# A change to a kernel

A Trainium2 kernel in raw Bass. Each change is traced through the code before it is run; then its result is given, and at the end why.

## The inputs

From the reference program:

~~~python
D_MODEL = 1024
BATCH = 1
SEQ = 512
DEPTH = 2
N_MIXERS = 2
SSM_GROUP = 16
SSM_GROUPS = D_MODEL // SSM_GROUP
SSM_STATE = 64
CONV_WIDTH = 3
FFN_HIDDEN = ((8 * D_MODEL + 3 * 256 - 1) // (3 * 256)) * 256
N_SSM_LAYERS = (DEPTH + 1) // 2
N_CONV_LAYERS = DEPTH // 2
RMS_EPS = 1e-6
DT_MIN = 1e-3
DT_MAX = 1e-1
N_ATTN_LAYERS = (DEPTH + 1) // 2
N_HGRN_LAYERS = DEPTH // 2
ATTN_HEAD_DIM = 64
ATTN_HEADS = D_MODEL // ATTN_HEAD_DIM
DILATED_PATTERNS = ((128, 1), (512, 4), (2048, 16))
N_GROUPS = len(DILATED_PATTERNS)
ROPE_THETA = 10000.0
HGRN_EXPAND = 128
HGRN_HEADS = D_MODEL // HGRN_EXPAND
HGRN_DK = HGRN_EXPAND
HGRN_DV = D_MODEL // HGRN_HEADS
HGRN_CHUNK = 64
D_FF = 4 * D_MODEL
LN_EPS = 1e-5
DEEPNORM_ALPHA = (2 * DEPTH) ** 0.25
DEEPNORM_BETA = (8 * DEPTH) ** -0.25
F32 = jnp.float32
_drawn_inputs = setup_inputs
def setup_inputs(seed=0):
    out = dict(first_inputs(seed))
    for name, value in second_inputs(seed + 1).items():
        if name != "x":
            out[name + "_2"] = value
    return out
def setup_inputs(seed=0):
    import zlib
    import numpy as np
    out = dict(_drawn_inputs(seed))
    spreads = {}
    factors = {'norm1_g': 4.498,
     'norm2_g': 6.319,
     'b_ada': 2.91,
     'ssm_a_re': 64.0,
     'ssm_a_im': 47.384,
     'ssm_log_step': 55.64,
     'ssm_b_re': 64.0,
     'ssm_b_im': 64.0,
     'ssm_c_re': 64.0,
     'ssm_c_im': 64.0,
     'final_g': 2.819,
     'hgrn_norm_g_2': 24.077,
     'lb_logits_2': 8.0}
    for name, (base, spread) in spreads.items():
        noise = np.random.default_rng([zlib.crc32(name.encode()), seed]).standard_normal(out[name].shape)
        drawn = base * np.exp(spread * noise) if base else spread * noise
        out[name] = __import__('jax').numpy.asarray(drawn.astype(out[name].dtype))
    for name, factor in factors.items():
        out[name] = (out[name] * factor).astype(out[name].dtype)
    return out
~~~

## The kernel

This version passes the check below. Parts that the changes do not touch are left out, as marked.

~~~python
import itertools
import math
from contextlib import ExitStack
import numpy as np
from concourse import mybir
from concourse.alu_op_type import AluOpType as ALU
F32 = mybir.dt.float32
F32R = mybir.dt.float32r
BF16 = mybir.dt.bfloat16
I32 = mybir.dt.int32
ACT = mybir.ActivationFunctionType
AX = mybir.AxisListType
# ... lines 13 to 15 left out
KT = D // P
HALF = 4 * 512
# ... lines 18 to 34 left out
P_FFN_B = P_CONVO + 2
P_ATTN = P_FFN_B + 17
P_ATTNO = P_ATTN + 24
# ... lines 38 to 53 left out
LAST = {1: P_FFN_A - 1, 2: P_CONV - 1, 3: P_FFN_B - 1, 4: P_ATTN - 1, 5: P_FFN_C - 1, 6: P_HGRN - 1, 7: P_FFN_D - 1, 8: N_PAIRS - 1}
# ... lines 55 to 61 left out
    before = 0 if n == 1 else 10 + 12 * (n - 2)
# ... lines 63 to 67 left out
    before = 0 if n == 1 else 7 + 9 * (n - 2)
# ... lines 69 to 75 left out
def half_width(p):
    if P_CONV <= p < P_CONVO:
        return (4 * 384, 4 * 384)
    if P_ATTN <= p < P_ATTNO:
        return (4 * 384, 4 * 384)
    if P_HGRN <= p < P_HGRNO:
        return (2048, 2048) if p in (P_HGRN, P_HGRNO - 1) else (1024, 1024)
    if p in (P_FFN_A + 15, P_FFN_A + 16, P_FFN_B + 15, P_FFN_B + 16):
        return (2048, 1024)
    return (2048, 2048)
def build(nc, xT, xU, cT, cC, adap, adaw, bada, norms, s5a, s5bc, s5d, wstream, convw, lnp, hgn, lbl,
          rot, masks, hmask, consts, jsel, gsel, out):
    with ExitStack() as ctx:
        masks = masks.bitcast(BF16)
        def sem(name):
            return ctx.enter_context(nc.semaphore(name))
# ... lines 92 to 111 left out
        raw = sb("raw", [P, 2, HALF])
# ... lines 113 to 135 left out
        ct = sb("ct", [P, 2 * T], c=s5)
        GS = sb("GS", [P, P + 8], c=s5)
        ABg = sb("ABg", [P, 8, 16], c=s5)
        JS = sb("JS", [1, 8, P], c=s5)
        prm = sb("prm", [P, 24, 32], c=s5)
        AP_ = sb("AP_", [P, 2, 9, 32], c=s5)
        QP = sb("QP", [P, 2, 8, 32], c=s5)
        AB_f = sb("AB_f", [P, 2, KT], c=s5)
        FT = sb("FT", [P, 2, 4, P], c=s5)
        Kf = sb("Kf", [P, 8, 64], c=s5)
        u_s = sb("u_s", [P, 2, T], c=s5)
        U_s = sb("U_s", [P, 2, 8, NC_S5], c=s5)
        rt = sb("rt", [P, 2, 4 * NC_S5], c=s5)
        Xin = sb("Xin", [P, 2, 4, NC_S5 + 1], c=s5)
        Yi = sb("Yi", [P, 8, 4, 16], c=s5)
        yv = sb("yv", [P, T], c=s5)
        s5.close()
        Hh = sb("Hh", [P, KT, T], F32R)
        Hl = sb("Hl", [P, KT, T], F32R)
        ws = ExitStack()
        Wh = sb("Wh", [P, 2, 2 * HALF], F32R, c=ws)
        Wl = sb("Wl", [P, 2, 2 * HALF], F32R, c=ws)
        ws.close()
        WhA, WlA, QKb = [], [], []
        for w, name in ((WhA, "WhA"), (WlA, "WlA")):
            for s in range(2):
                w.append(sb(name + str(s), [P, 8 * 384], F32R))
                QKb.append(sb(name + "_QK" + str(s), [P, 2, T]))
        tmp = sb("tmp", [P, 4, T])
        nv = sb("nv", [P, 3, T])
        mu = sb("mu", [P, T])
        SQA = nv[:, 1, :]
        at = ExitStack()
        ROT = tmp[:, 2:4, :]
        MK = sb("MK", [P, 4, 512], BF16, c=at)
        QK = sb("QK", [P, 6, T], c=at)
        V0 = sb("V0", [P, 6, P], c=at)
        V12 = sb("V12", [P, 4, 2 * P], c=at)
        QKT = ([QKb[x // 2][:, x % 2, :] for x in range(6)], [QK[:, x, :] for x in range(6)])
        swp = (mu, Rn)
        Pr = (nv[:, 0, :], nv[:, 1, :])
        PT = (nv[:, 2, :], sq[:, 0, :])
        V0T = sq[:, 1, :]
        sm = sb("sm", [P, 2, 4], c=at)
        at.close()
        hg = ExitStack()
        HM = sb("HM", [P, 4, P], c=hg)
        RST = sb("RST", [P, T], c=hg)
        HQ, HKD, HKE, HS0, HS1 = (sb(n, [P, T], c=hg) for n in ("HQ", "HKD", "HKE", "HS0", "HS1"))
        Hq = (HQ, sq[:, 1, :])
        Hkd = (HKD, tmp[:, 1, :])
        Hke = (HKE, tmp[:, 2, :])
        Hf = (HS1, nv[:, 0, :])
        Hb = (HS0, tmp[:, 0, :])
        Heb = (tmp[:, 3, :], nv[:, 2, :])
        Hemb = (mu, nv[:, 1, :])
        HkT = (HS0, mu)
        Ham = (HS1, tmp[:, 0, :])
        Hv = (nv[:, 0, :], nv[:, 2, :])
        Hln = (nv[:, 1, :], HS0)
        Hr = (Rn, HS1)
        Hon = tmp[:, 3, :]
        HV = sb("HV", [P, 4, 256], c=hg)
        SS = sb("SS", [P, 7, P], c=hg)
        hg.close()
        cv = ExitStack()
        CVb = sb("CVb", [P, 2 + T], c=cv)
        adab = sb("adab", [P, 2, HALF], c=cv)
        c_act2 = sb("c_act2", [P, D], c=cv)
        bada2 = sb("bada2", [P, 80], c=cv)
        cv.close()
        consts_in = sem("consts_in")
        s5a_in, bc_in, c_in, cst_in = sem("s5a_in"), sem("bc_in"), sem("c_in"), sem("cst_in")
        land_in = [sem("land_in" + str(i)) for i in range(4)]
        ada_pe, rho_done = sem("ada_pe"), sem("rho_done")
        x_in = sem("x_in")
        xu_in, xu2_in = sem("xu_in"), sem("xu2_in")
        late_in = sem("late_in")
        raw_in = [sem("raw_in0"), sem("raw_in1")]
        ada2_in = [sem("ada2_in0"), sem("ada2_in1")]
# ... lines 216 to 221 stand in the diff
        out_done = sem("out_done")
        v_ord = sem("v_ord")
        a_ord = sem("a_ord")
        nm_x = sem("nm_x")
        nm_sq = sem("nm_sq")
        nm_sa = sem("nm_sa")
        nm_mm = sem("nm_mm")
        nm_xs = sem("nm_xs")
        nm_mean = sem("nm_mean")
        nm_v = sem("nm_v")
        nm_r0 = sem("nm_r0")
        nm_t = sem("nm_t")
        nm_h = sem("nm_h")
        nm_l = sem("nm_l")
        nm_xb = sem("nm_xb")
        nm_m2, nm_ctr, nm_y = sem("nm_m2"), sem("nm_ctr"), sem("nm_y")
        acc_half = sem("acc_half")
        class Order:
            def __init__(self, eng, s):
                self.eng, self.s, self.n = eng, s, 0
            def step(self, ins):
                ins.then_inc(self.s, 1)
                self.n += 1
            def sync(self):
                self.eng.wait_ge(self.s, self.n)
            def link(self, ins):
                self.step(ins)
                self.sync()
        s5_s = {n: sem("s5_" + n) for n in (
            "fir", "mods", "cact", "ab", "sel", "rn", "ru", "abu", "tab", "e", "f", "tr", "ftc", "kx", "kf", "inc",
            "xin", "inter", "yi", "y", "gh", "gl", "xr", "us", "xu", "u", "f1", "row", "col", "rnp", "bb", "nc", "prm_a", "prm_v", "rot1")}
        lb_diff, lb_done = sem("lb_diff"), sem("lb_done")
        hid_t = sem("hid_t")
        hid_f = sem("hid_f")
        hid_h = sem("hid_h")
        hid_l = sem("hid_l")
        at_s = {n: sem("at_" + n) for n in (
            "swap",
            "qf",
            "swf",
            "qk",
            "v0t",
            "v0x",
            "v0",
            "v",
            "s",
            "max",
            "p",
            "pn",
            "pt",
            "ptc",
            "o",
            "otl")}
        def by_block(a, f):
            return a[:, 256 * f:256 * f + 256].rearrange("p (b r n) -> p r b n", b=4, r=2)
        def by_class2(a, f):
            return a[:, 256 * f:256 * f + 256].rearrange("p (r b n) -> p r b n", r=2, b=4)
        def w_part(w, wa, p, h, n):
            if P_ATTN <= p < P_ATTNO:
                return wa[p % 2][:, h * n:(h + 1) * n]
            return w[:, p % 2, h * HALF:h * HALF + n]
        def w_high(p, h, n):
            return w_part(Wh, WhA, p, h, n)
        def w_low(p, h, n):
            return w_part(Wl, WlA, p, h, n)
        def attn_bank(un, i):
            return (11 * un + i) % 4
        hg_s = {n: sem("hg_" + n) for n in (
            "sf",
            "f",
            "k1",
            "ln",
            "b",
            "bd",
            "ex",
            "sg",
            "qd",
            "ke",
            "kd",
            "v",
# ... lines 302 to 338 left out
        def _(sp):
# ... lines 340 to 343 left out
            for a in range(2):
                sp.dma_start(raw[:, a, :], adap[a]).then_inc(raw_in[a], 16)
# ... lines 346 to 351 left out
            for a in range(6, N_ADA_PE):
                sp.wait_ge(ada_pe, a - 5)
                sp.dma_start(raw[:, a % 2, :], adap[a]).then_inc(raw_in[a % 2], 16)
# ... lines 355 to 358 left out
            def load(p, widths):
                for h in range(2):
                    if isinstance(p, int) and p == 0:
                        sp.wait_ge(ada_pe, N_ADA_PE - 1 + h)
                    else:
                        sp.wait_ge(split_l, 2 * p - 1 + h)
                    sp.dma_start(raw[:, h, 0:widths[h]], wstream[p][:, h * HALF:h * HALF + widths[h]]).then_inc(raw_in[h], 16)
            def load_run(first, end):
                with sp.Fori(0, end - first) as i:
                    load(first + i, half_width(first))
            def load_swiglu(first):
                load_run(first, first + 15)
                load(first + 15, half_width(first + 15))
                load(first + 16, half_width(first + 16))
            load(0, half_width(0))
# ... lines 374 to 378 left out
            load(P_ATTN, half_width(P_ATTN))
            load(P_ATTN + 1, half_width(P_ATTN + 1))
# ... lines 381 to 383 left out
            load_run(P_ATTN + 2, P_ATTNO)
# ... lines 385 to 389 left out
            load(P_HGRN, half_width(P_HGRN))
# ... lines 391 to 402 left out
        def _(pe):
# ... lines 404 to 420 left out
            for k in range(N_ADA_PE):
# ... lines 422 to 431 left out
                else:
                    pe.wait_ge(raw_in[k % 2], 16 if k < 2 else 32)
                    w = raw[:, k % 2, :]
# ... lines 435 to 520 left out
            def wait_pair(p):
                pe.wait_ge(split_l, 2 * p + 2)
# ... lines 523 to 657 left out
            def attn_k_half(m, k, h):
# ... lines 659 to 661 left out
                mm(o, WhA[P_ATTN % 2][:, c0:c0 + P], hl, start=k == 0, stop=False)
                mm(o, WlA[P_ATTN % 2][:, c0:c0 + P], hh, start=False, stop=False)
                return mm(o, WhA[P_ATTN % 2][:, c0:c0 + P], hh, start=False, stop=k == KT - 1)
            def attn_tile(un, i):
                p, m = P_ATTN + 3 * un + i // 3, i % 3
                if m == 0:
                    pe.wait_ge(split_l, 2 * p + 2)
# ... lines 669 to 672 left out
            def attn_values(un, i):
                p = P_ATTN + 3 * un + 2
# ... lines 675 to 699 left out
            def scores(un, r):
                if r == 0:
                    pe.wait_ge(at_s["qk"], 6 * (un + 1))
                    if un == 0:
                        pe.wait_ge(late_in, 16 * 6)
                        pe.wait_ge(free_act, P_ATTN)
                        pe.wait_ge(free_dve, P_ATTN)
# ... lines 707 to 743 left out
            for un in range(8):
                if un == 0:
                    wait_pair(P_ATTN)
# ... lines 747 to 876 left out
            def unit_fill(un):
                fp, qp, vp = hgrn_parts(un)
                def fill(i):
                    if i == 0:
                        pe.wait_ge(split_l, 2 * vp[0] + 2)
# ... lines 882 to 889 left out
                    elif i == 4:
                        pe.wait_ge(split_l, 2 * fp[0] + 2)
                        pe.wait_ge(hg_s["st"], 2 * un)
                        hg_tile(fp, 0, 0, range(4))
                    else:
                        hg_tile(fp, 0, 0, range(4, KT), 1)
                        hg_tile(fp, 1, 1, range(KT), 3)
                        pe.wait_ge(split_l, 2 * qp[0] + 2)
# ... lines 898 to 902 left out
            def last_fill(i):
                fp, qp, vp = hgrn_parts(3)
                if i == 0:
                    pe.wait_ge(split_l, 2 * fp[0] + 2)
# ... lines 907 to 909 left out
                elif i == 4:
                    pe.wait_ge(split_l, 2 * qp[0] + 2)
# ... lines 912 to 925 left out
            def out_fill(i):
                if i == 0:
                    pe.wait_ge(split_l, 2 * P_HGRNO + 2)
# ... lines 929 to 958 left out
        def _(act):
# ... lines 960 to 978 left out
            def split(p, widths):
                s = p % 2
                for h in range(2):
# ... lines 982 to 984 left out
                    nc.scalar.copy(w_high(p, h, widths[h]), raw[:, h, 0:widths[h]]).then_inc(split_h, 1)
            def split_half(p, h):
# ... lines 987 to 991 left out
                w = half_width(p)[h]
                nc.scalar.copy(w_high(p, h, w), raw[:, h, 0:w]).then_inc(split_h, 1)
            SECOND = {2: P_CONV + 1, 5: P_FFN_C + 1, 7: P_FFN_D + 1}
            def ahead(p):
                if p + 1 in SECOND.values():
                    split_half(p + 1, 1)
                elif p + 1 < N_PAIRS:
                    split(p + 1, half_width(p + 1))
            def normed(n, h, ks, shift):
                c = half(h)
                for k in ks:
                    act.wait_ge(nm_t, normed_done(n, k, h))
                    if shift is None:
                        nc.scalar.copy(class_half(Hh[:, k, :], h), X[:, k, c].rearrange("p (n r) -> p n r", r=4)).then_inc(nm_h, 1)
                        continue
                    t = tmp[:, k % 4, c]
                    if n == 8:
                        if h and k >= 4:
                            t = centred(0)[:, k - 4, :]
                        A(X[:, k, c], t, ACT.Identity, bias=shift(k), scale=LNP[:, 6, k:k + 1]).then_inc(nm_l, 1)
                        continue
                    A(Hh[:, k, c], t, ACT.Identity, bias=shift(k)).then_inc(nm_h, 1)
                    if n in LN_INDEX:
                        A(X[:, k, c], t, ACT.Identity, bias=shift(k)).then_inc(nm_xb, 1)
            def norm(n, shift=None):
# ... lines 1017 to 1022 left out
                normed(n, 0, (0, 1), shift)
                squares(n, (4, 5), 1)
                normed(n, 0, (2, 3), shift)
                squares(n, (6, 7), 1)
                normed(n, 0, (4, 5), shift)
                if n == 4:
                    split_half(P_ATTN + 1, 0)
                    rsqrt_estimate(n, 1)
                    normed(n, 0, (6, 7), shift)
                    split_half(P_ATTN + 1, 1)
                else:
                    normed(n, 0, (6, 7), shift)
# ... lines 1035 to 1040 left out
                normed(n, 1, range(KT - 2 if n == 8 else KT), shift)
# ... lines 1042 to 1088 left out
            for t in range(KT):
# ... lines 1090 to 1103 left out
                if t == KT - 2:
                    split(0, half_width(0))
            act.wait_ge(s5_s["gl"], KT)
            for j in range(4):
# ... lines 1108 to 1123 left out
                if j < 3:
                    act.wait_ge(hid_t, 2 * j + 2)
                    act.sem_inc(free_act, 1)
# ... lines 1127 to 1136 left out
            normed(1, 0, (0, 1), shift1)
            gate_half1(0)
            squares(1, (6,), 1)
            normed(1, 0, (2, 3), shift1)
            gate_half1(1)
            act.wait_ge(hid_t, 10)
            act.sem_inc(free_act, 1)
            nc.scalar.preload_act_table_set("natural_log_exp_and_others")
            squares(1, (7,), 1)
            normed(1, 0, range(4, KT), shift1)
            rsqrt_estimate(1, 1)
            normed(1, 1, range(KT), shift1)
            hc = [10, 0]
            def act_free(n_hid_t):
                act.wait_ge(hid_t, n_hid_t)
                act.sem_inc(free_act, 1)
# ... lines 1153 to 1167 left out
            def down_pair(p):
                ahead(p)
                act.sem_inc(free_act, 1)
# ... lines 1171 to 1202 left out
            def attn_swap(un, i):
                n = 6 * un + i
                act.wait_ge(acc_ready, 4 * (P_ATTN + 3 * un + i // 3) + i % 3 + 1)
# ... lines 1206 to 1221 left out
            def attn_v0t(un):
                act.wait_ge(acc_ready, 4 * (P_ATTN + 3 * un + 2) + 1)
# ... lines 1224 to 1227 left out
            def attn_v12(un, i):
                act.wait_ge(acc_ready, 4 * (P_ATTN + 3 * un + 2) + i - 4)
# ... lines 1230 to 1236 left out
            for un in range(8):
                p = P_ATTN + 3 * un
                for i in range(9):
                    if i == 0:
                        if un:
                            attn_v12(un - 1, 8)
                            attn_v0(un - 1)
                            act.sem_inc(free_act, 3)
# ... lines 1245 to 1259 left out
            act.sem_inc(free_act, 2)
# ... lines 1261 to 1266 left out
            act.sem_inc(free_act, 1)
            act.sem_inc(free_act, 1)
# ... lines 1269 to 1360 left out
            act.sem_inc(free_act, P_HGRNO - P_HGRN)
            hg_core(3, P_HGRNO + 1, None)
            act.sem_inc(free_act, 1)
# ... lines 1364 to 1368 left out
        def _(dve):
# ... lines 1370 to 1373 left out
            def low(p, widths):
                s = p % 2
                for h in range(2):
                    dve.wait_ge(split_h, 2 * p + h + 1)
                    w = w_high(p, h, widths[h]).bitcast(F32)
                    TT(w_low(p, h, widths[h]), raw[:, h, 0:widths[h]], w, ALU.subtract).then_inc(split_l, 1)
            def low_half(p, h):
                dve.wait_ge(split_h, 2 * p + h + 1)
                w = half_width(p)[h]
                TT(w_low(p, h, w), raw[:, h, 0:w], w_high(p, h, w).bitcast(F32), ALU.subtract).then_inc(split_l, 1)
            def ahead(p):
                if p + 1 < N_PAIRS:
                    low(p + 1, half_width(p + 1))
# ... lines 1387 to 1468 left out
            def double(k, lo, hi):
# ... lines 1470 to 1477 left out
                step(TT(CS[:, 0, lo:hi, n:2 * n], p0[:, 1], p1[:, 0], ALU.subtract))
# ... lines 1479 to 1518 left out
            def s5_states(t):
# ... lines 1520 to 1529 left out
                step(TT(Q[:, 1], Q[:, 1], rt[:, 0], ALU.subtract))
# ... lines 1531 to 1540 left out
                step(TT(Xin[:, 0, :, 1:], q[0], r2[1], ALU.subtract))
                step(TT(Xin[:, 1, :, 1:], q[1], r2[0], ALU.add))
                sync()
                dve.sem_inc(s5_s["xin"], 1)
            def s5_low(t):
                dve.wait_ge(s5_s["gh"], t + 1)
                TT(Gl[:, t, :], PS[:, 7, :], Gh[:, t, :].bitcast(F32), ALU.subtract).then_inc(s5_s["gl"], 1)
# ... lines 1548 to 1577 left out
            for t in range(KT):
# ... lines 1579 to 1582 left out
                if t == KT - 1:
                    s5_kf(t)
                    low(0, half_width(0))
# ... lines 1586 to 1611 left out
            for j in range(4):
# ... lines 1613 to 1622 left out
                if j == 3:
                    link(TT(MODS[:, 24:40], MODS[:, 24:40], bada2[:, 8:24], ALU.add))
                    link(STT(AM[:, 1, :], MODS[:, 32:40], 1.0, NRM[:, 1, :], ALU.add, ALU.mult))
                    dve.sem_inc(s5_s["mods"], 1)
# ... lines 1627 to 1631 left out
                if j == 3:
                    low_half(P_FFN_A, 0)
# ... lines 1634 to 1641 left out
                dve.sem_inc(free_dve, 1)
# ... lines 1643 to 1658 left out
            def rstd(n, h, early=False):
                gain, bias, eps = NORM[n]
                ln, b, c = LN_INDEX.get(n), norm_bank(n, h), half(h)
                if ln is not None:
# ... lines 1663 to 1667 left out
                    if n == 8:
                        for k in (0, 2):
                            step(TT(tmp[:, k:k + 2, c], X[:, k:k + 2, c], twice(mu[:, c]), ALU.subtract))
                    else:
                        for k in range(AHEAD):
                            step(TT(tmp[:, k % 4, c], X[:, k, c], mu[:, c], ALU.subtract))
# ... lines 1674 to 1682 left out
            def scaled(n, k, h):
# ... lines 1684 to 1686 left out
                if n in LN_INDEX:
                    if k >= AHEAD:
                        link(TT(t, X[:, k, c], mu[:, c], ALU.subtract))
# ... lines 1690 to 1694 left out
            def last_pair(k):
                c = half(0)
                t = tmp[:, k % 4:k % 4 + 2, c]
                if k >= 4:
                    dve.wait_ge(nm_l, normed_done(8, k - 3, 0))
                    link(TT(t, X[:, k:k + 2, c], twice(mu[:, c]), ALU.subtract))
                TT(t, t, twice(Rn[:, c]), ALU.mult).then_inc(nm_t, 2)
            def last_half():
# ... lines 1703 to 1705 left out
                STT(nv[:, 2, c], PS[:, b, c], LN_EPS, mu[:, c], ALU.add, ALU.subtract).then_inc(nm_v, 1)
# ... lines 1707 to 1719 left out
                for k in (6, 7):
                    TS(X[:, k, c], centred(1)[:, k - 6, :], LNP[:, 6, k:k + 1], LNP[:, 7, k:k + 1], ALU.mult, ALU.add).then_inc(nm_y, 1)
            def lowp(n, k, h):
                gain, bias, eps = NORM[n]
                c = half(h)
                hh = Hh[:, k, :].bitcast(F32)
                dve.wait_ge(nm_h, normed_done(n, k, h))
                if bias is None:
                    TT(class_half(Hl[:, k, :], h), X[:, k, c].rearrange("p (n r) -> p n r", r=4), class_half(hh, h), ALU.subtract).then_inc(nm_l, 1)
                else:
                    STT(Hl[:, k, c], tmp[:, k % 4, c], bias(k), hh[:, c], ALU.add, ALU.subtract).then_inc(nm_l, 1)
            def normed(n, h, ks):
                for k in ks:
                    if n == 8:
                        if k % 2 == 0:
                            last_pair(k)
                        continue
                    if k == 0:
                        scaled(n, 0, h)
                    if k + 1 < KT:
                        scaled(n, k + 1, h)
                    lowp(n, k, h)
            for m in range(2):
                gated_tile(m, 0)
            add_square(1, 6, 0)
            low_half(P_FFN_A, 1)
            rstd(1, 0)
            normed(1, 0, (0, 1))
            gated_tile(0, 1)
            normed(1, 0, (2, 3))
            gated_tile(1, 1)
            add_square(1, 6, 1)
            dve.wait_ge(nm_x, tiles_done(1, 7, 1))
            dve.sem_inc(free_dve, 1)
            normed(1, 0, range(4, KT))
            rstd(1, 1)
            normed(1, 1, range(KT))
            def last_down(p, n, add):
                ln = LN_INDEX.get(n)
                def tiles(k, h):
                    c = half(h)
                    if k == 6 and h == 1:
                        add_square(n, 4, 1)
                        add_square(n, 5, 1)
                    if k == 4 and h == 0:
                        for x in range(1, 4):
                            add_square(n, x)
                    if h:
                        dve.wait_ge(acc_ready, 4 * p + k - 2)
                    else:
                        dve.wait_ge(acc_half, 2 * (n - 1) + k // 2 - 1)
                    add(k, PS[:, 4 * (p % 2) + 2 * h + k // 2 - 2, :].rearrange("p (m n) -> p m n", m=2), c)
                    if ln is not None:
                        for x in (k, k + 1) if k == 4 else (k,):
                            dve.wait_ge(nm_x, tiles_done(n, x, h))
                            sync()
                            ins = TT(nv[:, 0, c], nv[:, 0, c], X[:, x, c], ALU.add)
                            if n == 8 and h == 1 and x == KT - 2:
                                link(ins)
                                STT(nv[:, 0, c], nv[:, 0, c], -1.0, X[:, KT - 1, c], ALU.mult, ALU.subtract).then_inc(nm_xs, 1)
                            elif x < KT - 2:
                                step(ins)
                            else:
                                ins.then_inc(nm_xs, 1)
                    if k == 4 and h == 0:
                        add_square(n, 4, 0)
                        add_square(n, 5, 0)
                    if k == 6:
                        add_square(n, 6, h)
                ahead(p)
                tiles(4, 0)
                tiles(6, 0)
                rstd(n, 0)
                normed(n, 0, (0, 1))
                tiles(4, 1)
                normed(n, 0, (2, 3))
                tiles(6, 1)
                dve.wait_ge(nm_x, tiles_done(n, 7, 1))
                dve.sem_inc(free_dve, 1)
                if n == 4:
# ... lines 1800 to 1806 stand in the diff
                    if n == 8:
                        last_half()
                        return
# ... lines 1810 to 1817 stand in the diff
                TT(Gl[:, g, :], tmp[:, t % 4, :], Gh[:, g, :].bitcast(F32), ALU.subtract).then_inc(hid_l, 1)
            def up_swiglu(p, g0):
                ahead(p)
                for m in range(2):
                    t = hc[1] + m
                    dve.wait_ge(hid_t, hc[0] + m + 1)
                    dve.wait_ge(acc_ready, 4 * p + 3 + m)
                    TT(tmp[:, t % 4, :], PS[:, 4 * (p % 2) + 2 + m, :], tmp[:, t % 4, :], ALU.mult).then_inc(hid_f, 1)
                dve.wait_ge(hid_f, 10 + hc[1] + 2)
                dve.sem_inc(free_dve, 1)
                for m in range(2):
                    hidden_out(hc[1] + m, g0 + m)
                hc[0] += 2
                hc[1] += 2
            def down(p, m0, add, final=None, ln=False, fetch=True):
                if fetch:
                    ahead(p)
                for m in range(4):
                    dve.wait_ge(acc_ready, 4 * p + m + 1)
                    ins = add(m0 + m, PS[:, 4 * (p % 2) + m, :], slice(0, T))
                    if final is None:
                        step(ins)
                        continue
                    ins.then_inc(nm_x, 1)
                    k = m0 + m
                    if ln and k:
                        dve.wait_ge(nm_x, tiles_done(final, k, 0))
                        sync()
                        step(TT(nv[:, 0, :], X[:, 0, :] if k == 1 else nv[:, 0, :], X[:, k, :], ALU.add))
                if final is None:
                    sync()
                else:
                    dve.wait_ge(nm_x, tiles_done(final, m0 + 3, 0))
                dve.sem_inc(free_dve, 1)
            def gated(g2):
                return lambda k, ps, c: STT(X[:, k, c], ps, MODS[:, g2 + k:g2 + k + 1], X[:, k, c], ALU.mult, ALU.add)
            def swiglu(p0, g2, n):
                p = p0
                for tiles in DFF_CHUNKS0:
                    for j in range(tiles // 2):
                        up_swiglu(p, 2 * j)
                        if P_FFN_A <= p < P_FFN_A + 14:
                            ada2(12 + 2 * (p - P_FFN_A))
                            ada2(12 + 2 * (p - P_FFN_A) + 1)
                        if p == P_FFN_A + 1:
                            dve.wait_ge(ada2_used, 16)
                            link(TT(MODS[:, 40:48], MODS[:, 40:48], bada2[:, 24:32], ALU.add))
                        p += 1
                    for d in range(2):
                        if tiles == DFF_CHUNKS0[2] and d == 1:
                            if n == 2:
                                dve.wait_ge(ada2_used, len(ADA2))
                                link(TT(MODS[:, 48:96], MODS[:, 48:96], bada2[:, 32:80], ALU.add))
                                for i, c0 in ((2, 56), (3, 80)):
                                    link(STT(AM[:, i, :], MODS[:, c0:c0 + 8], 1.0, NRM[:, i, :], ALU.add, ALU.mult))
                                dve.sem_inc(s5_s["mods"], 1)
                            last_down(p, n, gated2(g2))
                        else:
                            down(p, 4 * d, gated(g2), n if tiles == DFF_CHUNKS0[2] else None)
                        if P_FFN_A <= p < P_FFN_A + 14:
                            ada2(12 + 2 * (p - P_FFN_A))
                            ada2(12 + 2 * (p - P_FFN_A) + 1)
                        p += 1
            def gated2(g2):
                def add(k, ps, c):
                    for m in range(2):
                        STT(X[:, k + m, c], ps[:, m, :], MODS[:, g2 + k + m:g2 + k + m + 1], X[:, k + m, c], ALU.mult, ALU.add).then_inc(nm_x, 1)
                return add
            def deepnorm(first, n_xb=0):
                def scaled_add(k, ps, c):
                    if n_xb:
                        dve.wait_ge(nm_xb, n_xb)
                    return STT(X[:, k, c], X[:, k, c], ALPHA, ps, ALU.mult, ALU.add)
                if first:
                    return scaled_add
                return lambda k, ps, c: TT(X[:, k, c], X[:, k, c], ps, ALU.add)
            def deepnorm2(first, n_xb=0):
                def add(k, ps, c):
                    x = X[:, k:k + 2, c]
                    if n_xb:
# ... lines 1898 to 1903 left out
            def sq_relu(p0, n):
                for ci in range(4):
                    for j in range(2):
# ... lines 1907 to 1912 left out
                        dve.sem_inc(free_dve, 1)
# ... lines 1914 to 1924 left out
            TT(LB[:, 2, :], LB[:, 1, :], LB[:, 0, :], ALU.subtract).then_inc(lb_diff, 1)
            link(V_.memset(CVb[:, 0:2], 0.0))
            for j in range(8):
# ... lines 1928 to 1939 left out
                dve.sem_inc(free_dve, 1)
                dve.wait_ge(hid_h, t + 1)
                TT(Gl[:, j, :], tmp[:, 3, :], Gh[:, j, :].bitcast(F32), ALU.subtract).then_inc(hid_l, 1)
# ... lines 1943 to 1978 left out
            def attn_out(un, lo=0, hi=4, bank=6):
# ... lines 1980 to 1983 left out
                ins = TT(Gl[:, un, :].rearrange("p (n r) -> p r n", r=4)[:, lo:hi, :], src, high.bitcast(F32), ALU.subtract)
# ... lines 1985 to 1988 left out
            for un in range(8):
                p = P_ATTN + 3 * un
                for i in range(9):
# ... lines 1992 to 1999 left out
                    if i % 3 < 2 and (un or i > 1):
                        low_half(p + i // 3 + 1, i % 3)
                dve.sem_inc(free_dve, 3 if un < 7 else 2)
            for r in range(4):
                attn_max(7, r)
                attn_weights(7, r)
                if r < 2:
                    low_half(P_ATTNO + 1, r)
# ... lines 2008 to 2010 left out
            dve.sem_inc(free_dve, 1)
# ... lines 2012 to 2016 left out
            def hg_gates(un):
# ... lines 2018 to 2026 left out
                for h in range(2):
# ... lines 2028 to 2032 left out
                    TT(Hf[h][:, :].rearrange("p (c i) -> p c i", i=64), bb[:, :, 63:64].broadcast_to([P, 8, 64]), bb, ALU.subtract).then_inc(hg_s["bd"], 1)
# ... lines 2034 to 2046 left out
            def low_next(p):
                for h in range(2):
                    low_half(p, h)
# ... lines 2050 to 2074 left out
            def hg_low(un, h):
                g = 2 * un + h
                dve.wait_ge(hg_s["gh"], g + 1)
                TT(Gl[:, g, :], Hon[:, :], Gh[:, g, :].bitcast(F32), ALU.subtract).then_inc(hg_s["gl"], 1)
                dve.wait_ge(hg_s["gl"], g + 1)
            def hg_core(un, p2, p3):
# ... lines 2081 to 2085 left out
                if un == 3:
                    low_half(p3, 0)
                    low_half(p3, 1)
# ... lines 2089 to 2096 left out
                low_half(p2, 0)
                hg_states(un, 1)
                low_half(p2, 1)
                hg_variance(un, 0)
                low_half(p3, 0)
                hg_normed(un, 0)
                hg_variance(un, 1)
                low_half(p3, 1)
# ... lines 2105 to 2113 left out
            dve.sem_inc(free_dve, P_HGRNO - P_HGRN)
# ... lines 2115 to 2119 left out
        def _(pool):
# ... lines 2121 to 2124 left out
                n[0] += 1
                pool.wait_ge(pord, n[0])
            pord = sem("pool_ord")
            TTg = g_.tensor_tensor
            def step(ins):
                ins.then_inc(pord, 1)
                n[0] += 1
            ar, ai = AP_[:, 0, :, :], AP_[:, 1, :, :]
            pr, lr, li = [prm[:, i, :] for i in range(24)], prm[:, 0, :], S5A[:, 1, :]
            part = etmp[:, :, :, :, :].rearrange("p c l i h -> p (c l i h)").rearrange("p (x j i) -> p x j i", x=4, i=32)
            def products4(xr, xi, yr, yi, n):
                step(TTg(part[:, 0, 0:n], xr, yr, ALU.mult))
                step(TTg(part[:, 1, 0:n], xi, yi, ALU.mult))
                step(TTg(part[:, 2, 0:n], xr, yi, ALU.mult))
                link(TTg(part[:, 3, 0:n], xi, yr, ALU.mult))
            def sums2(dr, di, n):
                step(TTg(dr, part[:, 0, 0:n], part[:, 1, 0:n], ALU.subtract))
                link(TTg(di, part[:, 2, 0:n], part[:, 3, 0:n], ALU.add))
            def rep(x, n):
                return x.rearrange("p (o i) -> p o i", o=1).broadcast_to([P, n, 32])
            def square(n):
                products4(ar[:, 1:n + 1, :], ai[:, 1:n + 1, :], rep(ar[:, n, :], n), rep(ai[:, n, :], n), n)
            def squared(n):
                sums2(ar[:, n + 1:2 * n + 1, :], ai[:, n + 1:2 * n + 1, :], n)
            pool.wait_ge(s5_s["rot1"], 1)
            square(1)
            step(TTg(pr[18], pr[16], lr, ALU.mult))
            step(TTg(pr[19], ai[:, 1, :], li, ALU.mult))
            step(TTg(pr[20], ai[:, 1, :], lr, ALU.mult))
            step(TTg(pr[21], pr[16], li, ALU.mult))
            squared(1)
            step(TTg(pr[18], pr[18], pr[19], ALU.add))
            step(TTg(pr[20], pr[20], pr[21], ALU.subtract))
            square(2)
            step(TTg(QP[:, 0, 0, :], pr[18], pr[17], ALU.mult))
            step(TTg(QP[:, 1, 0, :], pr[20], pr[17], ALU.mult))
            squared(2)
            square(4)
            squared(4)
            products4(ar[:, 1:8, :], ai[:, 1:8, :], rep(QP[:, 0, 0, :], 7), rep(QP[:, 1, 0, :], 7), 7)
            sums2(QP[:, 0, 1:8, :], QP[:, 1, 1:8, :], 7)
            pool.sem_inc(s5_s["tab"], 1)
            def s5_f(t):
                b = t % 2
                if t:
                    pool.wait_ge(s5_s["f"], t)
                link(TTg(ftmp[:, 0], qcoef(t, 0), bmat(t, 0), ALU.mult))
                link(TTg(ftmp[:, 1], qcoef(t, 1), bmat(t, 1), ALU.mult))
                if t >= 2:
                    pool.wait_ge(s5_s["tr"], 2 * t - 2)
                    pool.wait_ge(s5_s["bb"], t - 1)
                TTg(Ft[:, b, 0], ftmp[:, 0], ftmp[:, 1], ALU.subtract).then_inc(s5_s["f"], 1)
            def s5_e(t):
                b, i0 = t % 2, 4 * t
                def coef(c):
                    return AP_[:, c, 1:, i0:i0 + 4].rearrange("p j (i o) -> p j i o", o=1).broadcast_to([P, 8, 4, 16])
                def mat(m):
                    return m[:, i0:i0 + 4, :].rearrange("p (o i) h -> p o i h", o=1).broadcast_to([P, 8, 4, 16])
                cr, ci = BC[:, 2], BC[:, 3]
                pool.wait_ge(s5_s["e"] if t else s5_s["nc"], max(t, 1))
                link(TTg(etmp[:, 0], coef(0), mat(cr), ALU.mult))
                link(TTg(etmp[:, 1], coef(1), mat(ci), ALU.mult))
                if t >= 2:
                    pool.wait_ge(s5_s["kx"], t - 1)
                    pool.wait_ge(s5_s["inter"], t - 1)
                link(TTg(Et[:, b, 0], etmp[:, 0], etmp[:, 1], ALU.subtract))
                link(TTg(etmp[:, 0], coef(0), mat(nC[:, 1]), ALU.mult))
                link(TTg(etmp[:, 1], coef(1), mat(nC[:, 0]), ALU.mult))
                TTg(Et[:, b, 1], etmp[:, 0], etmp[:, 1], ALU.add).then_inc(s5_s["e"], 1)
            pool.wait_ge(bc_in, 16)
            s5_f(0)
            for t in range(KT):
                if t + 1 < KT:
                    s5_f(t + 1)
                s5_e(t)
            pool.wait_ge(s5_s["gl"], KT)
            pool.wait_ge(s5_s["y"], KT)
            pool.dma_start(c_act2[:, :], cT).then_inc(c2_in, 16)
            pool.dma_start(bada2[:, :], bada[:, 16:96]).then_inc(c2_in, 16)
            for a in range(len(ADA2)):
# ... lines 2205 to 2210 stand in the diff
           ffn_w_up_2, ffn_w_down_2):
    f = np.float32
    def col(v):
        v = np.asarray(v).reshape(*np.shape(v)[:-1], KT, P)
        return np.ascontiguousarray(np.moveaxis(v, -1, 0))
    x = np.asarray(x)[0]
    a = {}
    a["xT"] = np.ascontiguousarray(x.T.reshape(KT, P, T).transpose(1, 0, 2))
    a["xU"] = np.ascontiguousarray(x.reshape(NC_S5, CL, 64, 16)[:, ::-1].transpose(1, 3, 2, 0).reshape(P, 64, NC_S5))
    a["cT"] = np.ascontiguousarray(np.broadcast_to(np.asarray(c), (P, D)))
    a["cC"] = np.ascontiguousarray(np.asarray(c).reshape(KT, P).T)
    a["adap"] = np.ascontiguousarray(np.asarray(w_ada)[0][:, 0:HALF].reshape(KT, P, HALF))
    wa1 = np.asarray(w_ada).transpose(0, 2, 1).reshape(2 * N_ADA, 2, P, D).transpose(0, 2, 1, 3).reshape(2 * N_ADA, P, HALF)
    a["adaw"] = np.ascontiguousarray(wa1[N_ADA_PE:])
    a["bada"] = np.ascontiguousarray(np.asarray(b_ada).reshape(96, P).T)
    n1, n2 = np.asarray(norm1_g), np.asarray(norm2_g)
    a["norms"] = col(np.stack([n1[0], n2[0], n1[1], n2[1], np.asarray(final_g)]))
    def states(v):
        v = np.asarray(v)
        v = v.reshape(8, 2, 4, 64, *v.shape[2:])
        v = np.moveaxis(v, (1, 3), (0, 1))
        return np.ascontiguousarray(v.reshape(P, 32, *v.shape[4:]))
    ls = np.broadcast_to(np.asarray(ssm_log_step)[0][:, None], (64, 64))
    a["s5a"] = np.ascontiguousarray(np.stack([states(np.asarray(ssm_a_re)[0]), states(np.asarray(ssm_a_im)[0]), states(ls)], 1))
    a["s5bc"] = np.ascontiguousarray(np.stack([states(np.asarray(ssm_b_re)[0]), states(np.asarray(ssm_b_im)[0]),
                                               states(np.asarray(ssm_c_re)[0].transpose(0, 2, 1)), states(np.asarray(ssm_c_im)[0].transpose(0, 2, 1))], 1))
    a["s5d"] = col(np.asarray(ssm_d)[0])
    pairs = []
    def add(w):
        k = w.shape[0] // P
        n = w.shape[1]
        w = np.ascontiguousarray(w).reshape(k, P, n).transpose(1, 0, 2)
        blk = np.zeros((P, 2, HALF), f)
        blk[:, 0, :4 * n] = w[:, 0:4].reshape(P, -1)
        blk[:, 1, :(k - 4) * n] = w[:, 4:].reshape(P, -1)
        pairs.append(blk.reshape(P, 2 * HALF))
    wo = np.asarray(ssm_w_out)[0]
    for j in range(4):
        add(np.concatenate([wo[:, 256 * j:256 * j + 256], wo[:, D + 256 * j:D + 256 * j + 256]], 1))
    def swiglu(wi, wd):
        h = 0
        for tiles in DFF_CHUNKS0:
            for j in range(tiles // 2):
                c0 = h + 256 * j
                add(np.concatenate([wi[:, c0:c0 + 256], wi[:, FFN0 + c0:FFN0 + c0 + 256]], 1))
            for d_ in range(2):
                add(wd[h:h + tiles * P, 512 * d_:512 * d_ + 512])
            h += tiles * P
    swiglu(np.asarray(w_ffn_in)[0], np.asarray(w_ffn_out)[0])
    wc = np.asarray(conv_w_in)[0].reshape(D, 3, 8, P)
    for j in range(8):
        add(wc[:, :, j].reshape(D, 384))
    for j in range(2):
        add(np.asarray(conv_w_out)[0][:, 512 * j:512 * j + 512])
    swiglu(np.asarray(w_ffn_in)[1], np.asarray(w_ffn_out)[1])
    wa = np.asarray(attn_w_in_2)[0].reshape(D, 3, 3, 8, P)
    for un in range(8):
        add(np.concatenate([wa[:, 0, 0, un], wa[:, 0, 1, un], wa[:, 1, 0, un]], 1))
        add(np.concatenate([wa[:, 1, 1, un], wa[:, 2, 0, un], wa[:, 2, 1, un]], 1))
        add(np.concatenate([wa[:, 0, 2, un], wa[:, 1, 2, un], wa[:, 2, 2, un]], 1))
    for j in range(2):
        add(np.asarray(attn_w_out_2)[0][:, 512 * j:512 * j + 512])
    def sq_relu(wu, wd):
        for ci in range(4):
            for j in range(2):
                add(wu[:, 1024 * ci + 512 * j:1024 * ci + 512 * j + 512])
            for j in range(2):
                add(wd[1024 * ci:1024 * ci + 1024, 512 * j:512 * j + 512])
    sq_relu(np.asarray(ffn_w_up_2)[0], np.asarray(ffn_w_down_2)[0])
    wh = np.asarray(hgrn_w_in_2)[0].reshape(D, 3, 4, 256)
    add(np.concatenate([wh[:, 1, 0], wh[:, 0, 0]], 1))
    add(wh[:, 2, 0])
    for un in range(1, 3):
        for i in (2, 1, 0):
            add(wh[:, i, un])
    add(wh[:, 1, 3])
    add(np.concatenate([wh[:, 0, 3], wh[:, 2, 3]], 1))
    for j in range(2):
        add(np.asarray(hgrn_w_out_2)[0][:, 512 * j:512 * j + 512])
    sq_relu(np.asarray(ffn_w_up_2)[1], np.asarray(ffn_w_down_2)[1])
# ... lines 2291 to 2347 left out
~~~

## The check

Each version is built for the chip and then run in the instruction-level simulator with its race detector on. The run must end, and the outputs must be finite and agree with the reference within bounds. A version can fail by a data race, a semaphore race, a deadlock, NaN or inf, wrong values, a read of memory that it has not written, or a refusal by the build. The simulator fills memory that was never written with NaN and refuses most reads of bytes that still belong to an earlier tile. The race detector takes semaphore waits and drains, with what follows from them, as order. Queue order serves between TensorE's matmuls and transposes, except in the row-tile case below; on another engine it does not order a compute instruction's write after an earlier compute instruction's read, whatever the distance. It also counts as data races, when nothing orders them, two engines on one PSUM bank and 32-partition quadrant, reads included; two matmuls from different row tiles of one tiling mode into one bank and quadrant; and two Pool instructions in which different Q7 cores both read or both write the same 16 partitions, the cores being counted from each operand's start partition. A wait on an engine's compute instruction covers its earlier compute instructions. Most reads of SBUF or PSUM bytes last written under another tensor's name are refused, padding included.

## Change 1, to the kernel above

~~~diff
--- before.py
+++ after.py
@@ -216,6 +216,7 @@
         ada2_used, c2_in, c2_act = sem("ada2_used"), sem("c2_in"), sem("c2_act")
         split_h = sem("split_h")
         split_l = sem("split_l")
+        split_p = sem("split_p")
         acc_ready = sem("acc_ready")
         free_act = sem("free_act")
         free_dve = sem("free_dve")
@@ -1800,7 +1801,6 @@
                     normed(n, 0, (4, 5))
                     rstd(n, 1, early=True)
                     normed(n, 0, (6, 7))
-                    low_half(P_ATTN + 1, 0)
                     rstd_end(n, 1)
                 else:
                     normed(n, 0, range(4, KT))
@@ -1810,8 +1810,12 @@
                     rstd(n, 1)
                 normed(n, 1, range(4))
                 if n == 4:
-                    low_half(P_ATTN + 1, 1)
+                    dve.wait_ge(split_p, 1)
+                    dve.sem_inc(split_l, 1)
                 normed(n, 1, range(4, KT))
+                if n == 4:
+                    dve.wait_ge(split_p, 2)
+                    dve.sem_inc(split_l, 1)
             hc = [10, 0]
             def hidden_out(t, g):
                 dve.wait_ge(hid_h, t + 1)
@@ -2205,6 +2209,11 @@
                 if a >= 2:
                     pool.wait_ge(ada2_used, a - 1)
                 pool.dma_start(adab[:, a % 2, :], adaw[ADA2[a] - N_ADA_PE]).then_inc(ada2_in[a % 2], 16)
+            for h in range(2):
+                p = P_ATTN + 1
+                w = half_width(p)[h]
+                pool.wait_ge(split_h, 2 * p + h + 1)
+                TTg(w_low(p, h, w), raw[:, h, 0:w], w_high(p, h, w).bitcast(F32), ALU.subtract).then_inc(split_p, 1)
 def layout(x, c, norm1_g, norm2_g, w_ada, b_ada, ssm_a_re, ssm_a_im, ssm_log_step, ssm_b_re, ssm_b_im, ssm_c_re, ssm_c_im,
            ssm_d, ssm_w_out, conv_w_in, conv_w, conv_w_out, w_ffn_in, w_ffn_out, final_g, attn_w_in_2, attn_w_out_2,
            hgrn_w_in_2, hgrn_w_out_2, hgrn_norm_g_2, lb_logits_2, ln_mix_g_2, ln_mix_b_2, ln_ffn_g_2, ln_ffn_b_2,
~~~

### Trace

1. The hunks in order.
   - Hunk 1 adds a semaphore `split_p`.
   - Hunk 2 removes `low_half(P_ATTN + 1, 0)` from DVE in `last_down`, n == 4, between `normed(n, 0, (6, 7))` and `rstd_end(n, 1)`.
   - Hunk 3 removes `low_half(P_ATTN + 1, 1)`. It adds on DVE a wait `split_p` >= 1 with a `split_l` increment after `normed(n, 1, range(4))`, and a wait `split_p` >= 2 with a second increment after `normed(n, 1, range(4, KT))`.
   - Hunk 4 adds two Pool subtractions after the `adab` DMAs. They read `raw[:, h]` and `WhA`, write `WlA`, wait on `split_h` and increment `split_p`.

2. Operands of the new Pool instruction. With p = P_ATTN+1, `half_width(p)` gives (1536, 1536). `w_part` takes the attention arm, so `w_low(p, 0, 1536)` is `WlA[p % 2][:, 0:1536]` and h = 1 gives 1536:3072, inside the 8*384 = 3072 columns. `raw[:, h, 0:1536]` lies inside HALF = 2048. All three operands are [128, 1536], SBUF, starting at partition 0. The Trainium skill's GPSIMD page gives Pool elementwise `tensor_tensor` on SBUF; only PSUM is barred. The arithmetic is fp32, inputs are viewed as fp32, and the output is F32R as for DVE. The names `TTg`, `w_low`, `raw`, `half_width` are in scope.

3. Who writes the sources first? `raw[:, h]` is filled by SP in `load(P_ATTN + 1, ...)`. ACT copies it in `split_half` and increments `split_h`. Pool waits for 2p+1 at h = 0 and 2p+2 at h = 1, the same values `low_half` used. ACT's `raw_in` wait is in left-out lines, but the old `low_half` also had nothing else between it and the DMA, so that order had to come through `split_h`. Pool gets the identical chain, and the `WhA` read follows the ACT copy directly.

4. Can the `WlA` write overtake earlier readers of those bytes? `Wh` and `Wl` live in the closed stack `ws`, and `WhA0`, its 4096-byte QK companion, and so on lie over them: 12288 + 4096 = 16384 bytes per slot, equal to one slot of 2*HALF*4. So `WlA[p % 2]` overlays `Wl[:, p % 2]`, which pair P_ATTN-1 used. PE reads both high and low for that pair. ACT cannot write `WhA` of that slot before PE finishes it; its wait is in left-out lines. The printed `low` and `low_half` themselves wait only on `split_h`, even though DVE writes `Wl` that PE read. The order PE, ACT, `split_h`, writer therefore carries over to Pool. In `attn_k_half` the closing matmul of a tile reads the high part, consistent with high being released last.

5. Write after write: DVE's low part for P_ATTN-1 was followed by its `split_l`, PE's matmuls, ACT's copy and `split_h`. That chain ends at Pool, so a different engine writing now does not open it. The name at the next read is `WlA`, written by Pool as `WlA`; both halves cover all 3072 columns.

6. Does PE see the finished write? `attn_tile(0, 3)` waits `split_l` >= 2(P_ATTN+1)+2 = 2P_ATTN+4. Values: after low of P_ATTN, 2P_ATTN+2. First new increment gives 2P_ATTN+3, after `split_p` >= 1. Second gives 2P_ATTN+4, after `split_p` >= 2. Each is behind a wait on Pool's instruction, so PE inherits the order. The total number of increments is unchanged, so later waits such as 2(P_ATTN+2)+2 keep their meaning.

7. Can SP overwrite `raw` while Pool reads? `load(P_ATTN + 2)` waits 2(P_ATTN+2)-1+h = 2P_ATTN+3 for h = 0 and 2P_ATTN+4 for h = 1. These are exactly the increments after Pool's half 0 and half 1. Closed for both halves.

8. Could DVE's `sem_inc`, a sequencer instruction, run ahead of the in-flight `then_inc` of P_ATTN's low halves? Those were issued in `ahead(p)` at the head of `last_down`. Afterwards DVE waits `nm_x` for its own later adds in `tiles`, and a wait on a later instruction covers earlier ones. Both old increments have landed. The next `then_inc` on `split_l` (P_ATTN+2, at un = 0, i = 3) comes after both `sem_inc`. No `split_l` value has two candidates.

9. `split_p` is raised only by Pool, twice, with 1 and 2 awaited on DVE. Nothing lets the second instruction finish before the first: each core takes its share of the first before its share of the second, and a wait on the second covers the first. The two write disjoint columns and start at partition 0, so no foreign Q7 core touches a 16-partition group. Pool's preceding entries are DMA issues into `adab`, which these operands do not overlap.

10. Did the removed waits order anything else on DVE? Half 0's wait covered ACT up to `split_half(P_ATTN + 1, 0)`. ACT runs `normed(n, 0, (6, 7))` after that split, and DVE's `lowp(4, 7, 0)` waits `nm_h` for it before `rstd_end`. Half 1's wait covered ACT up to `split_half(P_ATTN + 1, 1)`; ACT's h = 1 copies come after, and `lowp(4, 0, 1)` waits `nm_h` on them. Both removed waits were already implied.

11. Is there a cycle? Pool's last `ada2_used` wait is met in FFN_A, where all ADA2 uses are awaited before mods. Then Pool needs `split_h` 2P_ATTN+3, from ACT, which needs `raw`. SP loads that after `split_l` 2P_ATTN+1 and 2P_ATTN+2, both given by `ahead` earlier. ACT's second half needs DVE's k = 6, 7 of half 0, issued before the DVE waits. Neither split needs `split_p`. When DVE reaches `split_p` >= 1, ACT has passed both splits by step 10, so no loop forms.

12. Later reuse: DVE's low of P_ATTN+3 rewrites the same `WlA` slot, behind ACT's copy, behind PE's pair P_ATTN+1, behind `split_l`, behind `split_p`. The same chain covers ACT rewriting `WhA` that Pool read. One more semaphore leaves the semaphore limit unthreatened by the names printed.

13. Weighing: no fault is met. The riskiest access is Pool's write of `WlA` over the old `Wl` slot, ordered by `pool.wait_ge(split_h, 2 * p + h + 1)`; its release to PE and SP is closed by the DVE waits on `split_p`. The remaining doubt is the builder's treatment of an F32R output on Pool and the left-out wait lines. The forecast is a pass.

Verdict before the run: it passes the check (chance of passing: 89 in 100).

### Result

The version passed the check. It also gave the right result on a Trainium2 chip.

## Why change 1 passed

A near version failed with a semaphore race:

~~~text
SemaphoreRace: DVE (I-20574) increments semaphore 123:split_l from 100 to 101 and is not ordered after SP (I-23380)'s wait for it >= 100, which can be met by Pool (I-23346) (incremented it to 100) and also by this update: on hardware the wait may pass after either.
~~~

From that version to this one:

~~~diff
--- before.py
+++ after.py
@@ -217,4 +217,5 @@
         split_h = sem("split_h")
         split_l = sem("split_l")
+        split_p = sem("split_p")
         acc_ready = sem("acc_ready")
         free_act = sem("free_act")
@@ -1808,5 +1809,12 @@
                         return
                     rstd(n, 1)
-                normed(n, 1, range(KT))
+                normed(n, 1, range(4))
+                if n == 4:
+                    dve.wait_ge(split_p, 1)
+                    dve.sem_inc(split_l, 1)
+                normed(n, 1, range(4, KT))
+                if n == 4:
+                    dve.wait_ge(split_p, 2)
+                    dve.sem_inc(split_l, 1)
             hc = [10, 0]
             def hidden_out(t, g):
@@ -2206,5 +2214,5 @@
                 w = half_width(p)[h]
                 pool.wait_ge(split_h, 2 * p + h + 1)
-                TTg(w_low(p, h, w), raw[:, h, 0:w], w_high(p, h, w).bitcast(F32), ALU.subtract).then_inc(split_l, 1)
+                TTg(w_low(p, h, w), raw[:, h, 0:w], w_high(p, h, w).bitcast(F32), ALU.subtract).then_inc(split_p, 1)
 def layout(x, c, norm1_g, norm2_g, w_ada, b_ada, ssm_a_re, ssm_a_im, ssm_log_step, ssm_b_re, ssm_b_im, ssm_c_re, ssm_c_im,
            ssm_d, ssm_w_out, conv_w_in, conv_w, conv_w_out, w_ffn_in, w_ffn_out, final_g, attn_w_in_2, attn_w_out_2,
~~~

The fragile place is the hand-over of `raw` and `WlA` through `split_l`. By the pair order in `layout`, P_ATTN is 48, so Pool works on pair 49, whose halves must take `split_l` from 98 to 99 and then to 100. SP's `load(P_ATTN + 2, ...)` waits for 99 before it refills half 0 of `raw`, and for 100 before half 1.

In the near version Pool raised `split_l` itself. Of SP's work, DVE's low part for half 0 of pair 50 needs only the refill that followed the wait for 99. Nothing placed DVE's increment after SP's wait for 100 or after Pool's second increment. Hence the message: Pool "incremented it to 100", DVE goes "from 100 to 101", and the wait can be met by either. If DVE's increment came before Pool's second one, SP could overwrite `raw[:, 1, ...]` while Pool still read it; no semaphore order excluded that, so the check refuses the ambiguous wait.

Now Pool raises `split_p`, and DVE runs `dve.wait_ge(split_p, 2)` and `dve.sem_inc(split_l, 1)` before it issues anything for pair 50. All increments of `split_l` are therefore in one engine's program, and 100 means that Pool's second half is complete. The deciding rule, that a wait must not be reachable by different unordered increments, comes from the check and its message. The data itself is ordered by `pool.wait_ge(split_h, 2 * p + h + 1)` and the waits for 99 and 100.

The trace in hindsight. Steps 6 to 8 decided the case: they count the two new increments as 2P_ATTN+3 and 2P_ATTN+4, match them to SP's waits, and put the next DVE increment, for P_ATTN+2, after both `sem_inc`. Step 8 rules out the near version's fault without having seen it.

Steps 3 and 4 rested on left-out ACT lines for the `raw_in` wait and for the release of the weight slot by PE. The pass and the correct chip result support them on the runs made. The pass also settles step 13's doubt: the build accepts an F32R output from a Pool `tensor_tensor`.

To carry over. When part of a stream of work moves to another engine, check whether both engines then raise the same counting semaphore, and whether each wait for a value, or else the increments it counts, is ordered before the other engine's next increment. Here a private semaphore, relayed by the engine that owns the count, keeps it sound.
